# A change to a kernel

A Trainium2 kernel in raw Bass. Each change is traced through the code before it is run; then its result is given, and at the end why.

## The inputs

From the reference program:

~~~python
D_MODEL = 2048
BATCH = 1
SEQ = 1024
DEPTH = 1
CHUNK = 64
D_MIX = D_MODEL
EPS = 1e-6
A_WIDTH = D_MIX // 4
A_GROUPS = 4
A_GDIM = A_WIDTH // A_GROUPS
A_BLOCK = 128
B_HEAD_DIM = 64
B_HEADS = (D_MIX // 2) // B_HEAD_DIM
B_KV_HEADS = 4
B_GQA = B_HEADS // B_KV_HEADS
B_WIDTH = B_HEADS * B_HEAD_DIM
B_KV_WIDTH = B_KV_HEADS * B_HEAD_DIM
WINDOW = 128
WIN_CHUNKS = WINDOW // CHUNK
BAND = WIN_CHUNKS * CHUNK
C_WIDTH = D_MIX - A_WIDTH - B_WIDTH
POOL_SIZES = (2, 4, 8, 16)
C_GROUPS = 4
C_GDIM = C_WIDTH // C_GROUPS
REL_BUCKETS = 32
REL_MAX_DIST = 128
IN_SIZES = (A_WIDTH, A_WIDTH, A_WIDTH,
            B_WIDTH, B_KV_WIDTH, B_KV_WIDTH, B_WIDTH,
            C_WIDTH, C_WIDTH)
D_IN = A_WIDTH * 3 + B_WIDTH * 2 + B_KV_WIDTH * 2 + C_WIDTH * 2
kernel_name = "hybrid_gmlp_swa_pool_streaming_encoder"
_drawn_inputs = setup_inputs
def setup_inputs(seed: int = 0) -> dict:
    key = jax.random.key(seed)
    ks = jax.random.split(key, 13)
    f32 = jnp.float32
    n = lambda k, shape: jax.random.normal(k, shape, dtype=f32)
    return {
        "x": n(ks[0], (BATCH, SEQ, D_MODEL)),
        "norm_g": 1.0 + 0.1 * n(ks[1], (DEPTH, D_MODEL)),
        "w_in": n(ks[2], (DEPTH, D_MODEL, D_IN)) * D_MODEL ** -0.5,
        "a_ln_g": 1.0 + 0.1 * n(ks[3], (DEPTH, A_WIDTH)),
        "a_ln_b": 0.1 * n(ks[4], (DEPTH, A_WIDTH)),
        "a_w_s": n(ks[5], (DEPTH, A_GROUPS, A_BLOCK, A_BLOCK)) * A_BLOCK ** -0.5,
        "a_b_s": 1.0 + 0.1 * n(ks[6], (DEPTH, A_GROUPS, A_BLOCK)),
        "b_sinks": n(ks[7], (DEPTH, B_HEADS)),
        "rel_bias": 0.5 * n(ks[8], (REL_BUCKETS, B_HEADS)),
        "c_w_pool": n(ks[9], (DEPTH, C_GROUPS, C_GDIM, C_GDIM)) * C_GDIM ** -0.5,
        "c_scale": 1.0 + 0.1 * n(ks[10], (DEPTH, C_WIDTH)),
        "w_out": n(ks[11], (DEPTH, D_MIX, D_MODEL)) * D_MIX ** -0.5,
        "final_g": 1.0 + 0.1 * n(ks[12], (D_MODEL,)),
    }
def setup_inputs(seed=0):
    import zlib
    import numpy as np
    out = dict(_drawn_inputs(seed))
    spreads = {}
    factors = {'a_ln_g': 3.791,
     'a_ln_b': 3.707,
     'a_b_s': 2.991,
     'b_sinks': 33.159,
     'rel_bias': 3.246,
     'c_scale': 2.752}
    for name, (base, spread) in spreads.items():
        noise = np.random.default_rng([zlib.crc32(name.encode()), seed]).standard_normal(out[name].shape)
        drawn = base * np.exp(spread * noise) if base else spread * noise
        out[name] = __import__('jax').numpy.asarray(drawn.astype(out[name].dtype))
    for name, factor in factors.items():
        out[name] = (out[name] * factor).astype(out[name].dtype)
    return out
~~~

## The kernel

This version passes the check below. Parts that the changes do not touch are left out, as marked.

~~~python
import math
from contextlib import ExitStack
import numpy as np
import concourse.bass as bass
from concourse import mybir
ALU = mybir.AluOpType
ACT = mybir.ActivationFunctionType
AX = mybir.AxisListType
F32 = mybir.dt.float32
F32R = mybir.dt.float32r
P = 128
SEQ, D = 1024, 2048
HALVES = 2
HS = SEQ // HALVES
ST = HS // P
KT = D // P
# ... lines 17 to 26 left out
PAIRS = 7
PAIR_F, PAIR_TA, PAIR_TB, PAIR_C, PAIR_A, PAIR_O = range(6)
PRODUCTS = 7
STEPS = 2 * PRODUCTS
CHUNKS = PAIRS * STEPS
TOTAL = CHUNKS
# ... lines 33 to 39 stand in the diff
FIRST = (Q_A11, Q_A12, Q_S3, Q_S2, Q_S1, Q_S4, Q_A22)
ORDERS = (FIRST, EARLY, LATE, LATE, EARLY, EARLY, EARLY)
def step(p, g):
    return STEPS * p + g
def early(p):
    return ORDERS[p] is not LATE
FIRST_BLOCKS = ((B11, B21, B12),) + tuple((B21, B11, B12) if early(p) else (B11, B12, B22) for p in range(1, PAIRS))
BUFS = [(0, 1, 2)]
# ... lines 48 to 60 left out
    for before in range(p):
# ... lines 62 to 81 left out
PIECE_AT = tuple(step(PAIR_TA, 8) + m for m in range(16)) + tuple(step(PAIR_TB, 11) + m for m in range(16))
PIECE_OF = {t: m for m, t in enumerate(PIECE_AT)}
# ... lines 84 to 88 left out
SUM_S3 = {3: (0, 1, 2, 3), 4: (4, 5, 6, 7)}
SUM_S2 = {5: (0, 1, 2, 3), 6: (4, 5, 6, 7)}
# ... lines 91 to 107 stand in the diff
    return STEPS + n
M_ORDER = (0, 1, 2, 3, 4, 5, 6, 7, 12, 13, 14, 15, 9, 11, 8, 10)
# ... lines 110 to 120 left out
def stage_table():
    stored, table, items, sums = [0] * STAGES, {}, 0, 0
    for t, kind, i, pairs in JOBS:
        before = tuple(stored)
        if kind == "m":
            stored[pairs[0]] += 16
        elif kind == "s":
# ... lines 128 to 149 left out
def build(nc, x, x_t, w_b, norm_g, ln_g, ln_b, w_s, b_s, sinks, rel_bias, one_hot, inv_count, w_pool,
# ... lines 151 to 157 left out
    with ExitStack() as ctx:
# ... lines 159 to 162 left out
        def place(name, shape, dt=F32, offset=None):
            size = 4 * int(np.prod(shape[1:]))
            if offset is None:
                offset = at[0]
                at[0] += size
            assert offset % 32 == 0 and offset + size <= base + 4 * arena_floats, name
            return nc.alloc_sbuf_tensor_at(name, shape, dt, offset=offset)
# ... lines 170 to 173 left out
        def sem(name):
            return ctx.enter_context(nc.semaphore(name))
        kb = 2048
# ... lines 177 to 184 left out
        at_x1 = at[0]
# ... lines 186 to 188 left out
        at_ln = at[0]
# ... lines 190 to 193 left out
        at_k = at[0]
# ... lines 195 to 205 left out
        probs = place("probs", [P, HIST + HS])
        at_pt = at[0]
        probs_t = place("probs_t", [P, HS])
        rstd_row = [place(f"rstd_row{h}", [P, HS]) for h in range(HALVES)]
        diagonal = [row[:].rearrange("p (t i) -> p t i", t=ST) for row in rstd_row]
        at_stage = at[0]
        stage = place("stage", [P, 4, HS], F32R)
        stage_b = place("stage_b", [P, 4, HS], F32R, offset=at_raw)
        k2_hi = place("k2_hi", [P, HS], F32R, offset=at_probs)
        k2_lo = place("k2_lo", [P, HS], F32R, offset=at_pt)
        v2 = place("v2", [P, ST, P], offset=at_q)
        Wb = [[place(f"w_b{b}{c}", [P, GW], offset=at_op + (16 * c + 4 * b) * kb) for c in range(2)] for b in range(3)]
        def quad(name, offset):
            return place(name, [P, 4, HS], offset=offset)
        at_a = (at_op + 12 * kb, at_op + 28 * kb, at_x1, at_x1 + 4 * kb)
        at_b = (at_raw, at_raw + 4 * kb, at_va, at_ln)
        y11 = [quad("kv11", at_b[0]), quad("ta11", at_a[0]), quad("tb11", at_b[0]), quad("tc11", at_a[3]), quad("tg11", at_b[2]),
               quad("o11", at_a[1]), quad("u11", at_b[0])]
        y12 = [quad("va12", at_b[1]), quad("ta12", at_a[1]), quad("tb12", at_b[1]), quad("tc12", at_a[1]), quad("tg12", at_k),
# ... lines 225 to 227 left out
        y22 = [quad("va22", at_stage), quad("ta22", at_a[3]), quad("tb22", at_b[3]), quad("tc22", at_a[0]), quad("tg22", at_bias),
               quad("o22", at_a[2]), quad("u22", at_b[3])]
        x_quads = {"a11": [quad(f"xa{h}", at_x1 + 4 * h * kb) for h in range(2)],
                   "a12": [quad(f"xb{h}", at_a[h]) for h in range(2)],
                   "a21": [quad("xc0", at_ln), quad("xc1", at_k + 8 * kb)],
# ... lines 233 to 240 stand in the diff
        stages = (stage[:, 0:2, :], stage[:, 2:4, :], stage_b[:, 0:2, :], stage_b[:, 2:4, :],
                  stage_c[:, 0:2, :], stage_c[:, 2:4, :])
        q_tiles = ((y11[PAIR_TA], y21[PAIR_TA]), (y12[PAIR_TB], y22[PAIR_TB]))
        q_lo = tuple(tuple(place(f"q_lo{b}{h}", [P, 4, HS], F32R, offset=at_q_lo) for h, at_q_lo in enumerate(pair))
                     for b, pair in enumerate(((at_a[0], at_a[2]), (at_b[1], at_b[3]))))
        q_gates = ((y12[PAIR_TA], y22[PAIR_TA]), (y11[PAIR_TB], y21[PAIR_TB]))
        q_from = (((PAIR_TA, Q_A11), (PAIR_TA, Q_A22)), ((PAIR_TB, Q_S4), (PAIR_TB, Q_S1)))
# ... lines 248 to 250 left out
        pool_x = place("pool_x", [P, HIST + HS], offset=at_raw)
        pool_a = place("pool_a", [P, HIST + HS], offset=at_raw + 4 * 528)
        pool_b = place("pool_b", [P, HIST + HS], offset=at_raw + 8 * 528)
        aux = place("aux", [P, HS], offset=at_q)
        mixed_0 = place("mixed_0", [P, 4, HS], offset=at_a[1])
        mixed_1 = place("mixed_1", [P, 4, HS], offset=at_b[1])
        final_g_sb = place("final_g_sb", [P, D], offset=at_v)
        residual = place("residual", [P, ST, 512], offset=at_stage)
        norm_g_sb = sb("norm_g_sb", [P, KT])
        minus_g_sb = sb("minus_g_sb", [P, KT])
# ... lines 261 to 304 left out
        def sum_tiles(r):
            first, second = ((y11[PAIR_TA], y21[PAIR_TA]), (y12[PAIR_TB], y22[PAIR_TB]), c_out, a_out)[r // 2]
            j = 2 * (r % 2)
            return first[:, j, :], first[:, j + 1, :], second[:, j, :], second[:, j + 1, :]
        def m_tile(n):
            kt = M_ORDER[n]
            return (y11[PAIR_TA], y12[PAIR_TB], a_out[0], c_out[0])[kt // 4][:, kt % 4, :]
# ... lines 312 to 324 left out
        norm_g_loaded = sem("norm_g_loaded")
        a11_loaded = [sem(f"a11_loaded{i}") for i in range(KB)]
        a12_loaded, a21_loaded, a22_loaded = ([sem(f"{a}_loaded{h}") for h in range(2)] for a in ("a12", "a21", "a22"))
        bank_done = [sem(f"bank_done{i}") for i in range(ST)]
        f_hi_done, f_lo_done = sem("f_hi_done"), sem("f_lo_done")
# ... lines 330 to 336 stand in the diff
        table_made = sem("table_made")
        root_done, rstd_done, diagonal_made = sem("root_done"), sem("rstd_done"), sem("diagonal_made")
        rows_made, rows_copied = sem("rows_made"), sem("rows_copied")
# ... lines 340 to 348 left out
        sgu_ready, mixed_done = sem("sgu_ready"), sem("mixed_done")
        mixed_saved, mixed_loaded = sem("mixed_saved"), [sem(f"mixed_loaded{h}") for h in range(HALVES)]
# ... lines 351 to 379 left out
        def wait_stored(eng, kind, i, after=True, pairs=range(STAGES)):
# ... lines 381 to 390 left out
        def _(sp):
            def load_first(n, part):
                sp.dma_start(Wb[BUFS[0][0]][n][:, 512 * part:512 * part + 512],
                             w_b[0, FIRST_BLOCKS[0][0], n, :, 512 * part:512 * part + 512]
                             ).then_inc(first_loaded[4 * n + part], 16)
            def load_a11(r):
                sp.dma_start(a11[r][:], x_t[0, r]).then_inc(a11_loaded[r], 16)
            def load_quad(name, h, done):
                half, k0 = {"a12": (0, KB), "a21": (1, 0), "a22": (1, KB)}[name]
                sp.dma_start(x_quads[name][h][:], x_t[half, k0 + 4 * h:k0 + 4 * h + 4].rearrange("k p s -> p k s")
                             ).then_inc(done[h], 16)
            def save_first(n):
                for k in range(4):
                    q, i, hi, lo = first_slot(n, k)
                    sp.wait_ge(f_lo_done, first_index(n, k))
                    sp.dma_start(x_parts[q, i].rearrange("p h s -> p (h s)"),
# ... lines 407 to 418 stand in the diff
                for dst, src in ((rel_sb[:], rel_bias), (one_hot_sb[:], one_hot), (sink_sb[:], rows(sinks, HEADS)),
                                 (inv_sb[:].rearrange("p g i -> p (g i)"), rows(inv_count, 4 * HIST)),
# ... lines 421 to 427 stand in the diff
                    sp.dma_start(dst, src).then_inc(ln_loaded, 16)
            def save_table():
# ... lines 430 to 439 left out
            def save_mixed(half):
                sp.wait_ge(mixed_done, 4 * half + 4)
# ... lines 442 to 474 left out
            def load_s(n):
# ... lines 476 to 480 left out
                if n == STEPS * PAIR_O + 1:
                    wait_stored(sp, "m", 13)
                if n == STEPS * PAIR_O + 3:
                    wait_stored(sp, "m", 15)
                if n == STEPS * PAIR_O + 4:
                    wait_stored(sp, "t", 3)
                if n == STEPS * PAIR_O + 5:
                    wait_stored(sp, "t", 7)
                for k in range(4):
# ... lines 490 to 494 left out
                    if n < STEPS + 2:
# ... lines 496 to 499 left out
            def load_w(buf, p, block_of, c):
                sp.dma_start(Wb[buf][c][:], w_b[p, block_of, c]).then_inc(w_loaded[buf][c], 16)
# ... lines 502 to 505 left out
            def pair_loads(n):
                p, j = divmod(n, STEPS)
                first, second, third = BUFS[p]
# ... lines 509 to 515 stand in the diff
                            sums_done(p, 5 + c)
                            load_w(first, p, B22, c)
                            split_done(n)
                            load_w(third, p, B21, c)
                        if j == 10 + c:
                            sums_done(p, 7 + c)
                            load_w(third, p + 1, FIRST_BLOCKS[p + 1][0], c)
                        if j == 11 + c:
                            split_done(10 + c)
                            load_w(first, p + 1, FIRST_BLOCKS[p + 1][1], c)
                        if j == 13:
                            split_done(12 + c)
                            load_w(second, p + 1, FIRST_BLOCKS[p + 1][2], c)
                    elif early(p):
                        if j == c:
                            split_done(n)
                            load_w(first, p, B22, c)
                        if j == 6 + c:
                            split_done(n)
                            load_w(third, p, B12, c)
                        if j == 9 + c:
                            sums_done(p, 5 + c)
                            load_w(first, p, B21, c)
                        if following and j == 10 + c:
                            split_done(n)
                            load_w(third, p + 1, FIRST_BLOCKS[p + 1][0], c)
# ... lines 542 to 574 left out
            def second_values():
# ... lines 576 to 579 left out
                sp.dma_start(v_prev[0:64, 1:HALVES * ST, :], v_second[64:128, 0:HALVES * ST - 1, :]
                             ).then_inc(v2_loaded, 16)
            def result_loads(n):
                p, j = divmod(n, STEPS)
                if n == STEPS * PAIR_A + 5:
# ... lines 585 to 589 left out
                if n == STEPS * PAIR_A + 7:
# ... lines 591 to 594 left out
                if n == STEPS * PAIR_A + 13:
                    sp.wait_ge(a_done, 1)
                    sp.dma_start(y11[PAIR_O][:], x_rows(0, 0)).then_inc(first_res_loaded, 16)
                if n == STEPS * PAIR_O + 2:
                    sp.wait_ge(a_done, 2)
                    sp.dma_start(final_g_sb[:], rows(final_g, D)).then_inc(final_g_loaded, 16)
                if n == STEPS * PAIR_O + 8:
                    sp.dma_start(y11[PAIR_O + 1][:], x_rows(0, 2)).then_inc(first_res_loaded, 16)
                if p >= PAIR_O:
                    i = 3 * (p - PAIR_O)
                    for k, (at_step, m, c) in enumerate(((6, 0, 1), (9, 1, 1), (12, 1, 0))):
                        if j == at_step:
# ... lines 607 to 615 stand in the diff
            second, third = BUFS[0][1:]
            load_w(second, 0, FIRST_BLOCKS[0][1], 0)
            load_quad("a12", 0, a12_loaded)
            save_first(0)
            load_w(second, 0, FIRST_BLOCKS[0][1], 1)
            load_quad("a12", 1, a12_loaded)
# ... lines 622 to 650 stand in the diff
                    if n == AT_SGU[half][1] + 2:
                        save_mixed(half)
                if J == PIECE_AT[15] + 1:
                    second_keys()
                if J == PIECE_AT[15] + 3:
# ... lines 656 to 663 stand in the diff
                                              (2, y11[PAIR_O + 1], y_normed, 4), (3, y12[PAIR_O + 1], y_normed, 8)):
                        sp.wait_ge(done, count)
# ... lines 666 to 677 left out
        def _(pool):
            settled = [0]
            def settle(ins):
                settled[0] += 1
                ins.then_inc(pool_settled, 1)
                pool.wait_ge(pool_settled, settled[0])
            pool.memset(ones[:], 1.0).then_inc(consts_set, 1)
            pool.memset(eps_sb[:], EPS).then_inc(consts_set, 1)
            settle(pool.memset(ident[:], 0.0))
# ... lines 687 to 697 left out
        def _(sc):
# ... lines 699 to 742 left out
            def first_hi(n, k):
                q, i, hi, lo = first_slot(n, k)
                src, scale = first_source(q, i)
                if q == Q_A12:
                    sc.wait_ge(a12_loaded[i // 4], 16)
                elif q == Q_A11:
                    sc.wait_ge(a11_loaded[i], 16)
                elif q == Q_S2:
                    sc.wait_ge(s2_made, i + 1)
                elif q == Q_S1:
                    sc.wait_ge(s1_made, i + 1)
                elif q == Q_S4:
                    sc.wait_ge(s4_made, i + 1)
                elif q == Q_S3:
                    sc.wait_ge(s3_made, i + 1)
                else:
                    sc.wait_ge(a22_scaled, i + 1)
                if n >= 2:
                    if k < 3:
                        sc.wait_ge(s_free, 3 * (n - 2) + k + 1)
                    else:
                        sc.wait_ge(group_done, n - 2 + 1)
                    sc.wait_ge(f_saved[i], 16 * (n // 2))
                if scale is None:
                    sc.activation(hi, src[:], ACT.Copy).then_inc(f_hi_done, 1)
                else:
                    sc.activation(hi, src[:], ACT.Copy, scale=scale).then_inc(f_hi_done, 1)
            def scale_a22(r):
# ... lines 771 to 777 stand in the diff
                sc.wait_ge(consts_set, 3)
                sc.wait_ge(rows_squared, ST * (half + 1))
                sc.activation(root_row[:, half, :], ssq_x[:, ST * half:ST * half + ST], ACT.Sqrt, bias=eps_sb[:],
                              scale=1.0 / D).then_inc(root_done, 1)
            def copy_rows(half):
                sc.wait_ge(rows_made, half + 1)
                sc.activation(rstd_row[half][:], E[1], ACT.Copy).then_inc(rows_copied, 1)
            def keys_values(half):
                sc.wait_ge(rstd_done, half + 1)
                sc.wait_ge(f_lo_done, 4 * STEPS)
                if half == 1:
                    sc.wait_ge(v2_saved, 16)
                for st in range(ST):
                    if half == 0:
                        sc.wait_ge(y11_summed, st + 1)
                    else:
                        sc.wait_ge(y_added, added(PAIR_F, Q_A22, st))
# ... lines 795 to 804 left out
            def va_out(half):
                sc.wait_ge(rstd_done, half + 1)
                for st in range(ST):
                    sc.wait_ge(y_added, added(PAIR_F, (Q_S4, Q_S1)[half], st))
# ... lines 809 to 856 left out
            def copy_first(p, sts):
                if p == PAIR_TA:
                    sc.wait_ge(f_lo_done, 4 * STEPS)
# ... lines 860 to 878 left out
            def copy_s3(sts):
                for st in sts:
                    wait_chain(sc, bank_done, group_done, ORDERS[PAIR_F].index(Q_S3), st)
                    sc.activation(y21[PAIR_F][:, st, :], N[st][:], ACT.Copy).then_inc(u_copied, 1)
            def copy_u(p, sts):
                if p == PAIR_TA:
                    sc.wait_ge(rows_squared, ROW_TILES)
# ... lines 886 to 894 left out
            def copies_of(J, before):
                pp, jj = divmod(J - 1 if before else J, STEPS)
                sts = (ST - 1,) if before else range(ST - 1)
                if jj % 2 == 1:
# ... lines 899 to 905 left out
                    if q == Q_S2 and early(pp) and pp > PAIR_F and before:
# ... lines 907 to 926 left out
            def exponentials(m):
# ... lines 928 to 930 left out
                for b in range(4):
                    part = logits[:, b, :]
                    sc.activation(part, part, ACT.Exp, bias=minus_max[:, b:b + 1], accum_out=row_sum[:, b:b + 1]
# ... lines 934 to 944 stand in the diff
                    copies_of(J, True)
                if J == 0:
                    for k in range(4):
                        split_hi(1, (k,))
                        first_hi(1, k)
                elif J + 1 < TOTAL:
# ... lines 951 to 961 stand in the diff
                for half in range(HALVES):
                    if J == AT_ROOT[half]:
                        row_roots(half)
                    if J == AT_TURN[half] + 1:
                        keys_hi(half)
                    if J == AT_ROWS[half] + 1:
                        copy_rows(half)
                    if J == AT_KV[half]:
                        keys_values(half)
                    if J == AT_GELU[half]:
                        va_out(half)
                    if J == AT_STATS[half]:
# ... lines 974 to 980 left out
                was_p, was_j = divmod(J - 1, STEPS)
                if J >= 2 * STEPS:
# ... lines 983 to 986 left out
                for n, (t, tile, rstd, fn) in enumerate(GATES):
# ... lines 988 to 1011 left out
        def _(ve):
            settled = [0]
            def settle(ins):
                settled[0] += 1
                ins.then_inc(dve_settled, 1)
                ve.wait_ge(dve_settled, settled[0])
# ... lines 1018 to 1024 left out
            def first_lo(n, k):
                q, i, hi, lo = first_slot(n, k)
                src, scale = first_source(q, i)
                ve.wait_ge(f_hi_done, first_index(n, k))
                if scale is None:
                    ve.tensor_tensor(lo, src[:], hi.bitcast(F32), ALU.subtract).then_inc(f_lo_done, 1)
                else:
                    ve.scalar_tensor_tensor(out=lo, in0=src[:], scalar=scale, in1=hi.bitcast(F32), op0=ALU.mult,
                                            op1=ALU.subtract).then_inc(f_lo_done, 1)
# ... lines 1034 to 1045 stand in the diff
            def sum_s4(r):
                ve.scalar_tensor_tensor(out=a12[r][:], in0=a12[r][:], scalar=gain(Q_S4, r), in1=a11[r][:],
                                        op0=ALU.mult, op1=ALU.subtract).then_inc(s4_made, 1)
            def row_norms(half):
# ... lines 1050 to 1052 left out
                settle(ve.tensor_scalar(score_scale[:, half, :], rstd_col[:, half, :], DH ** -0.5, None, ALU.mult))
                ve.wait_ge(consts_set, 3)
                ve.tensor_tensor(diagonal[half], ident[:].unsqueeze(1).broadcast_to([P, ST, P]),
                                 rstd_col[:, half, :].unsqueeze(2).broadcast_to([P, ST, P]), ALU.mult
# ... lines 1057 to 1064 left out
            def previous_values():
# ... lines 1066 to 1068 left out
                ve.tensor_copy(v_prev[0:64, 1:HALVES * ST, :], v[64:128, 0:HALVES * ST - 1, :]).then_inc(v_ready, 1)
# ... lines 1070 to 1087 left out
            def mixed(half, j):
                ve.wait_ge(sgu_ready, 4 * half + j + 1)
                ve.tensor_tensor(va[half][:, :, P * j:P * j + P],
                                 SGU_BANKS[half][j][:].rearrange("p (b i) -> p b i", b=4),
                                 b_s_sb[:, j, :].unsqueeze(1).broadcast_to([P, 4, P]), ALU.add).then_inc(mixed_done, 1)
# ... lines 1093 to 1124 left out
            def weight_sums(n):
# ... lines 1126 to 1135 left out
                elif early(p):
# ... lines 1137 to 1156 left out
            def first_of_y21(p):
                if p == PAIR_TB:
                    ve.wait_ge(k_turned, 4)
# ... lines 1160 to 1166 stand in the diff
                elif p == PAIR_C:
                    wait_stored(ve, "t", 1)
                elif p == PAIR_A:
                    ve.wait_ge(pool_ready, 8)
                elif p == PAIR_O:
                    wait_stored(ve, "t", 5)
                else:
                    wait_stored(ve, "t", 7)
            def add_chain(p, q, sts):
# ... lines 1176 to 1178 left out
                for st in sts:
# ... lines 1180 to 1194 left out
                        add(y11[p], st, y11[p])
                    elif q == Q_S2:
# ... lines 1197 to 1204 stand in the diff
                        elif early(p):
                            ve.wait_ge(y_added, added(p, Q_S2, st))
# ... lines 1207 to 1212 left out
                    elif q == Q_S4:
                        ve.wait_ge(y_added, added(p, Q_S1, st))
                        add(y12[p], st, y12[p])
                    elif q == Q_S3:
# ... lines 1217 to 1225 left out
                    else:
                        ve.wait_ge(y_added, added(p, Q_S1 if p == PAIR_F else Q_S3, st))
                        add(y21[p], st, y21[p])
            def sum_y11(st):
                ve.wait_ge(first_copied, first_copies(PAIR_F, st))
                ve.wait_ge(p1_copied, p1_copies(PAIR_F, st))
                ve.tensor_tensor(y11[PAIR_F][:, st, :], y11[PAIR_F][:, st, :], y12[PAIR_F][:, st, :], ALU.add
                                 ).then_inc(y11_summed, 1)
            def sum_y21(st):
                ve.wait_ge(u_copied, u_copies(PAIR_F, st))
                ve.wait_ge(y_added, added(PAIR_F, Q_S2, st))
# ... lines 1237 to 1253 left out
            def weigh(i):
# ... lines 1255 to 1258 left out
                ve.tensor_tensor(y[:], y[:], final_g_sb[:, 512 * c:512 * c + 512].unsqueeze(1).broadcast_to([P, ST, 512]),
                                 ALU.mult).then_inc(y_weighed, 1)
            def scale_rows(n):
                tile, rstd = GATES[n][1:3]
                ve.wait_ge(rows_copied, HALVES)
# ... lines 1264 to 1291 left out
            def pool_gate(u):
# ... lines 1293 to 1296 left out
                ve.scalar_tensor_tensor(out=tile, in0=E[1], scalar=c_scale_sb[:, j:j + 1], in1=tile,
                                        op0=ALU.mult, op1=ALU.mult).then_inc(c_done, 1)
            def softmax_scores(m):
# ... lines 1300 to 1308 left out
                for c in range(2):
                    rows = slice(64 * c, 64 * c + 64)
# ... lines 1311 to 1322 left out
                ve.tensor_scalar(minus_max[:], row_max[:], -1.0, None, ALU.mult).then_inc(shifted, 1)
# ... lines 1324 to 1328 left out
            def values_out(m):
# ... lines 1330 to 1333 left out
                ve.tensor_tensor(q_tiles[blk][half][:, i % 4, at:at + 256], O_bank[:, 0:256],
                                 q_gates[blk][half][:, i % 4, at:at + 256], ALU.mult).then_inc(o_evac, 1)
            def softmax_norm(m):
                ve.wait_ge(exp_done, 4 * m + 4)
                scores = logits[:, :, 0:P]
                settle(ve.reciprocal(row_inv[:], row_sum[:]))
                ve.tensor_tensor(scores, scores, row_inv[:].unsqueeze(2).broadcast_to([P, 4, P]),
                                 ALU.mult).then_inc(p_ready, 1)
            def finish_first():
# ... lines 1343 to 1348 left out
                for y in (y11[PAIR_O + 1], y12[PAIR_O + 1]):
                    for st in range(ST):
                        ve.tensor_scalar(y[:, st, :], y[:, st, :], rstd_y[0][:, st:st + 1], None, ALU.mult
# ... lines 1352 to 1357 left out
            def second_norm(st, count):
                ve.wait_ge(y_inverted, count)
                for y, c in ((y22[PAIR_O + 1], 3), (y21[PAIR_O + 1], 2)):
                    ve.scalar_tensor_tensor(out=y[:, st, :], in0=y[:, st, :], scalar=rstd_y[1][:, st:st + 1],
# ... lines 1362 to 1373 stand in the diff
                if n > 0 and j % 2 == 0:
                    was_p, was = divmod(n // 2 - 1, PRODUCTS)
                    add_chain(was_p, ORDERS[was_p][was], (ST - 1,))
                if n == 0:
                    for k in range(4):
                        split_lo(1, (k,))
                        first_lo(1, k)
                if 0 < n < STEPS - 1:
                    if n <= 8:
                        weight_sums(n)
                    for r in SUM_S3.get(n, ()):
                        sum_s3(r)
                    for r in SUM_S2.get(n, ()):
                        sum_s2(r)
                    for r in SUM_S1.get(n, ()):
                        sum_s1(r)
                    for r in SUM_S4.get(n, ()):
                        sum_s4(r)
                    split_lo(J + 1)
                    for k in range(4):
                        first_lo(n + 1, k)
# ... lines 1395 to 1402 left out
                if STEPS <= J + 1 < TOTAL:
# ... lines 1404 to 1406 left out
                for k, gate in enumerate(GATES):
# ... lines 1408 to 1410 left out
                    values_out(PIECE_OF[J - 3])
                if J - 1 in PIECE_OF:
# ... lines 1413 to 1419 stand in the diff
                    settle(ve.memset(w_s_sb[64:128, :, 0:64], 0.0))
                for half in range(HALVES):
                    if J == AT_ROOT[half]:
                        row_norms(half)
                    if J == AT_TURN[half] + 1:
                        keys_lo(half)
                    if J == AT_STATS[half]:
                        layer_stats(half)
                    if J == AT_NORM[half][0]:
# ... lines 1429 to 1431 left out
                    if J == AT_NORM[half][1]:
                        layer_norm(half, 2)
                        layer_norm(half, 3)
                    for k in range(2):
# ... lines 1436 to 1442 stand in the diff
                    pool_gate(u)
                if 0 <= u + 1 < 8:
                    pool_half(u + 1)
                if J == step(PAIR_A, 7):
                    ve.wait_ge(mixed_loaded[0], 16 * 4)
                    ve.wait_ge(y_gated, 7)
                    settle(ve.tensor_tensor(mixed_0[:], mixed_0[:], y11[PAIR_A][:], ALU.mult))
                if J == step(PAIR_A, 10):
                    ve.wait_ge(y_gated, 8)
                    ve.tensor_tensor(a_out[0][:], a_out[0][:], mixed_0[:], ALU.mult).then_inc(a_done, 1)
                if J == step(PAIR_A, 13):
                    ve.wait_ge(mixed_loaded[1], 16 * 4)
                    ve.wait_ge(y_gated, 9)
                    settle(ve.tensor_tensor(a_out[1][:], a_out[1][:], mixed_1[:], ALU.mult))
                if J == step(PAIR_O, 0):
                    ve.wait_ge(y_gated, 10)
                    ve.tensor_tensor(a_out[1][:], a_out[1][:], y21[PAIR_A][:], ALU.mult).then_inc(a_done, 1)
# ... lines 1460 to 1465 left out
                for k, t in enumerate((8, 11, 13)):
                    if p >= PAIR_O and j == t:
                        add_residual(p, k)
                for i, t in enumerate((step(PAIR_O, 5), step(PAIR_O, 11), step(PAIR_O, 13), step(PAIR_O + 1, 1),
# ... lines 1470 to 1485 left out
        def _(pe):
# ... lines 1487 to 1497 left out
                pe.matmul(E[0][0:HEADS, 0:REL], rel_sb[:], one_hot_sb[:], start=True, stop=True).then_inc(table_made, 1)
# ... lines 1499 to 1505 stand in the diff
                pe.wait_ge(k_scaled, ST * (half + 1))
# ... lines 1507 to 1512 left out
            def bank_free(n, st):
# ... lines 1514 to 1519 left out
                elif q == Q_A11:
                    pe.wait_ge(p1_copied, p1_copies(p, st))
                elif q == Q_S3 and p == PAIR_F:
# ... lines 1523 to 1525 left out
            def operand_ready(n, k):
                b = 4 * n + k
                if n < STEPS:
                    pe.wait_ge(f_lo_done, first_index(n, k))
# ... lines 1530 to 1599 left out
            def scores(m):
# ... lines 1601 to 1603 left out
                if m == 0:
                    pe.wait_ge(k_lo_done, 4)
                    pe.wait_ge(mixed_done, 2 * ST)
# ... lines 1607 to 1610 left out
                for tl in range(2):
                    at = P * (2 * tp + tl)
                    q0 = HS * half + at
                    for k, (q_part, k_part) in enumerate(((q_hi, k_hi), (q_hi, k_lo), (tile_lo, k_hi))):
                        for a in range(2):
                            rows = slice(64 * a, 64 * a + 64)
# ... lines 1617 to 1619 left out
            def transpose(m):
                pe.wait_ge(p_ready, m + 1)
                if m == 0:
                    pe.wait_ge(mixed_done, 2 * ST)
# ... lines 1624 to 1628 left out
            def values(m):
# ... lines 1630 to 1637 left out
                for tl in range(2):
                    st = ST * half + 2 * tp + tl
                    for a in range(2):
                        d, at = slice(64 * a, 64 * a + 64), (2 * tl + a) * P
                        for c, vals in enumerate((v_prev, v)):
                            mm = pe.matmul(O_bank[64 * a:64 * a + 64, P * tl + 64 * c:P * tl + 64 * c + 64],
                                           vals[:, st, d], probs_t[:, at + 64 * c:at + 64 * c + 64],
                                           start=True, stop=True)
                mm.then_inc(o_ready, 1)
# ... lines 1647 to 1660 stand in the diff
                mm.then_inc(sgu_ready, 1)
            def pool_map(u):
# ... lines 1663 to 1669 left out
            for J in range(TOTAL):
                if J == TOTAL - 2:
                    last_product()
                elif J == 0:
                    warm_up()
                    first_step()
                elif J < TOTAL - 2:
# ... lines 1677 to 1685 left out
                for half in range(HALVES):
# ... lines 1687 to 1748 left out
~~~

## The check

Each version is built for the chip and then run in the instruction-level simulator with its race detector on. The run must end, and the outputs must be finite and agree with the reference within bounds. A version can fail by a data race, a semaphore race, a deadlock, NaN or inf, wrong values, a read of memory that it has not written, or a refusal by the build. The simulator fills memory that was never written with NaN and refuses most reads of bytes that still belong to an earlier tile.

## Change 1, to the kernel above

~~~diff
--- before.py
+++ after.py
@@ -33,7 +33,7 @@
 Q_A12, Q_A11, Q_S2, Q_S1, Q_S4, Q_S3, Q_A22 = range(PRODUCTS)
 B11, B12, B21, B22 = range(4)
 KB = KT // 2
-WARM_UP = 20
+WARM_UP = 16
 S_SLOTS = 8
 EARLY = (Q_A12, Q_A11, Q_S2, Q_S1, Q_S4, Q_S3, Q_A22)
 LATE = (Q_A11, Q_S2, Q_S3, Q_S1, Q_S4, Q_A12, Q_A22)
@@ -91,17 +91,16 @@
 SUM_S1 = {7: (0, 1, 2, 3), 8: (4, 5, 6, 7)}
 SUM_S4 = {9: (0, 1, 2, 3), 10: (4, 5, 6, 7)}
 ROW_TILES = HALVES * ST
-ROWS_LOADED = {10: (0, 1), 11: (2, 3), 13: (4, 5), 15: (6, 7)}
-ROWS_SQUARED = {12: (0, 1), 13: (2, 3), 15: (4, 5), 17: (6, 7)}
-AT_ROOT = (13, 17)
-AT_ROWS = (14, 20)
-AT_KV = (14, 18)
-AT_TURN = (15, 19)
+ROWS_LOADED = {5: 0, 6: 1, 7: 2, 8: 3, 9: 4, 10: 5, 11: 6, 12: 7}
+AT_ROOT = (10, 14)
+AT_ROWS = (12, 16)
+AT_KV = (13, 17)
+AT_TURN = (14, 18)
 AT_TABLE = 8
-AT_GELU = (14, 18)
-AT_STATS = (15, 19)
-AT_NORM = ((16, 17), (19, 20))
-AT_SGU = ((18, 19), (20, 21))
+AT_GELU = (13, 15)
+AT_STATS = (14, 16)
+AT_NORM = ((15, 16), (17, 18))
+AT_SGU = ((17, 18), (19, 20))
 K_1 = (0, 2, 4, 6, 12, 14, 8, 10)
 K_2 = (1, 3, 5, 7, 13, 15, 9, 11)
 def s2(n):
@@ -233,8 +232,9 @@
                    "a22": [quad(f"xd{h}", at_k + 4 * h * kb) for h in range(2)]}
         a11, a12, a21, a22 = ([x_quads[name][r // 4][:, r % 4, :] for r in range(KB)]
                               for name in ("a11", "a12", "a21", "a22"))
-        row_tile = [place(f"rows{t}", [P, D], offset=((at_ln, at_k + 8 * kb), (at_x1, at_x1 + 4 * kb))[min(t // 2, 1)][t % 2])
-                    for t in range(ROW_TILES)]
+        row_homes = (at_stage, at_ln, at_k + 8 * kb, at_x1, at_x1 + 4 * kb)
+        row_buffers = [place(f"rows{i}", [P, D], offset=home) for i, home in enumerate(row_homes)]
+        row_tile = [row_buffers[max(t - ST + 1, 0)] for t in range(ROW_TILES)]
         kv = (y11[PAIR_F], y21[PAIR_F])
         va = (y12[PAIR_F], y22[PAIR_F])
         stage_c = place("stage_c", [P, 4, HS], F32R, offset=at_b[3])
@@ -330,7 +330,7 @@
         f_saved = [sem(f"f_saved{i}") for i in range(S_SLOTS)]
         a22_scaled, s3_made, s2_made, s1_made, s4_made = (sem("a22_scaled"), sem("s3_made"), sem("s2_made"),
                                                           sem("s1_made"), sem("s4_made"))
-        rows_loaded, rows_squared = [sem(f"rows_loaded{i}") for i in range(4)], sem("rows_squared")
+        rows_loaded, rows_squared = [sem(f"rows_loaded{i}") for i in range(5)], sem("rows_squared")
         ln_loaded = sem("ln_loaded")
         consts_loaded, consts_set = sem("consts_loaded"), sem("consts_set")
         table_copied, table_stored, bias_loaded = sem("table_copied"), sem("table_stored"), sem("bias_loaded")
@@ -407,12 +407,14 @@
                                  s_ring[:, i, :, :].bitcast(F32).rearrange("p h s -> p (h s)")).then_inc(f_saved[i], 16)
             def load_rows(t):
                 if t == 0:
+                    sp.wait_ge(f_lo_done, 20)
+                elif t < ST:
+                    sp.wait_ge(rows_squared, t)
+                elif t < ST + 2:
                     sp.wait_ge(f_lo_done, 40)
-                if t == 2:
+                else:
                     sp.wait_ge(s4_made, KB)
-                if t >= 4:
-                    sp.wait_ge(rows_squared, t - 1)
-                sp.dma_start(row_tile[t][:], x[P * t:P * t + P, :]).then_inc(rows_loaded[t if t < 4 else 2 + t % 2], 16)
+                sp.dma_start(row_tile[t][:], x[P * t:P * t + P, :]).then_inc(rows_loaded[max(t - ST + 1, 0)], 16)
             def rows(a, n):
                 return bass.AP(a.tensor, 0, [[0, P], [1, n]])
             def load_constants():
@@ -421,7 +423,7 @@
                                  (w_pool_sb[:].rearrange("p g i -> p (g i)"), w_pool), (c_scale_sb[:], c_scale)):
                     sp.dma_start(dst, src).then_inc(consts_loaded, 16)
             def load_layer_constants():
-                sp.wait_ge(rows_squared, 4)
+                sp.wait_ge(rows_squared, 5)
                 for dst, src in ((ln_g_sb[:], rows(ln_g, 512)), (ln_b_sb[:], rows(ln_b, 512)),
                                  (w_s_sb[:].rearrange("p g i -> p (g i)"), w_s),
                                  (b_s_sb[:].rearrange("p g i -> p (g i)"), rows(b_s, 512))):
@@ -509,7 +511,7 @@
                 following = p + 1 < PAIRS
                 for c in range(2):
                     if p == PAIR_F:
-                        if j == 1 + c:
+                        if j == c:
                             split_done(2 + c)
                             load_w(second, p, B22, c)
                         if j == 8 + c:
@@ -607,9 +609,9 @@
                             if i + k > 0:
                                 sp.wait_ge(res_added, i + k)
                             sp.dma_start(residual[:], x_rows(m, 2 * (p - PAIR_O) + c)).then_inc(res_loaded, 16)
-            load_first(0, 0)
             sp.dma_start(norm_g_sb[:], norm_g).then_inc(norm_g_loaded, 16)
             load_a11(0)
+            load_first(0, 0)
             for r in range(1, KB):
                 load_first(r // 4, r % 4)
                 load_a11(r)
@@ -622,29 +624,26 @@
             for n in range(CHUNKS):
                 J = n
                 save_jobs(J)
+                if n in ROWS_LOADED:
+                    load_rows(ROWS_LOADED[n])
                 if n < STEPS - 1:
                     save_first(n + 1)
-                if n == 0:
-                    load_w(third, 0, FIRST_BLOCKS[0][2], 0)
-                    load_quad("a21", 0, a21_loaded)
+                if n < 2:
+                    load_w(third, 0, FIRST_BLOCKS[0][2], n)
+                    load_quad("a21", n, a21_loaded)
+                if n in (2, 3):
+                    load_quad("a22", n - 2, a22_loaded)
                 pair_loads(n)
-                if n == 1:
-                    load_w(third, 0, FIRST_BLOCKS[0][2], 1)
-                    load_quad("a21", 1, a21_loaded)
-                    load_quad("a22", 0, a22_loaded)
-                if n == 2:
-                    load_quad("a22", 1, a22_loaded)
                 if n == 5:
                     load_constants()
                 if n == AT_TABLE + 2:
                     save_table()
+                if n == 11:
+                    load_layer_constants()
                 if n == 14:
-                    load_layer_constants()
-                if n == 16:
                     sp.wait_ge(table_stored, 16)
+                    sp.wait_ge(rows_squared, 6)
                     load_bias(0)
-                for t in ROWS_LOADED.get(n, ()) if n < STEPS - 1 else ():
-                    load_rows(t)
                 for half in range(HALVES):
                     if n == AT_TURN[half] + 2:
                         save_keys_values(half)
@@ -656,8 +655,6 @@
                     second_values()
                 if STEPS <= n + 2 < CHUNKS:
                     load_s(n + 2)
-                for t in ROWS_LOADED.get(n, ()) if n >= STEPS - 1 else ():
-                    load_rows(t)
                 result_loads(n)
                 if n == CHUNKS - 2:
                     for c, y, done, count in ((0, y11[PAIR_O], y_scaled, 4), (1, y12[PAIR_O], y_scaled, 8),
@@ -771,7 +768,7 @@
                 sc.wait_ge(a22_loaded[r // 4], 16)
                 sc.activation(a22[r][:], a22[r][:], ACT.Copy, scale=gain(Q_A22, r)).then_inc(a22_scaled, 1)
             def square_rows(t):
-                sc.wait_ge(rows_loaded[t if t < 4 else 2 + t % 2], 16 * max(t // 2, 1))
+                sc.wait_ge(rows_loaded[max(t - ST + 1, 0)], 16 * (t + 1) if t < ST else 16)
                 sc.activation(row_tile[t][:], row_tile[t][:], ACT.Square, accum_out=ssq_x[:, t:t + 1]
                               ).then_inc(rows_squared, 1)
             def row_roots(half):
@@ -934,11 +931,10 @@
                                   ).then_inc(exp_done, 1)
             sc.wait_ge(consts_set, 1)
             sc.activation(root_ln[:], ones[:, 0:4], ACT.Copy).then_inc(act_warm, 1)
+            sc.wait_ge(norm_g_loaded, 16)
             for k in range(4):
+                first_hi(0, k)
                 split_hi(0, (k,))
-                if k == 0:
-                    sc.wait_ge(norm_g_loaded, 16)
-                first_hi(0, k)
             for J in range(TOTAL):
                 p, j = divmod(J, STEPS)
                 if 0 < J < 2 * STEPS:
@@ -951,11 +947,11 @@
                     split_hi(J + 1)
                 for r in SCALE_A22.get(J, ()):
                     scale_a22(r)
+                if J - 1 in ROWS_LOADED:
+                    square_rows(ROWS_LOADED[J - 1])
                 if 0 < J < STEPS - 1:
                     for k in range(4):
                         first_hi(J + 1, k)
-                for t in ROWS_SQUARED.get(J, ()):
-                    square_rows(t)
                 if J == AT_TABLE + 1:
                     sc.wait_ge(table_made, 1)
                     sc.activation(table_sb[:], E[0][0:HEADS, 0:REL], ACT.Copy).then_inc(table_copied, 1)
@@ -1034,12 +1030,10 @@
             def sum_s3(r):
                 ve.wait_ge(a21_loaded[r // 4], 16)
                 ve.tensor_tensor(a11[r][:], a11[r][:], a21[r][:], ALU.subtract).then_inc(s3_made, 1)
-                ve.wait_ge(s3_made, r + 1)
             def sum_s2(r):
                 ve.wait_ge(a22_scaled, r + 1)
                 ve.scalar_tensor_tensor(out=a11[r][:], in0=a11[r][:], scalar=minus_g_sb[:, r:r + 1], in1=a22[r][:],
                                         op0=ALU.mult, op1=ALU.add).then_inc(s2_made, 1)
-                ve.wait_ge(s2_made, r + 1)
             def sum_s1(r):
                 ve.scalar_tensor_tensor(out=a21[r][:], in0=a21[r][:], scalar=norm_g_sb[:, r:r + 1], in1=a22[r][:],
                                         op0=ALU.mult, op1=ALU.add).then_inc(s1_made, 1)
@@ -1160,7 +1154,9 @@
                 else:
                     wait_stored(ve, "t", 1)
             def first_of_y22(p):
-                if p == PAIR_TA:
+                if p == PAIR_F:
+                    ve.wait_ge(rows_squared, ST)
+                elif p == PAIR_TA:
                     ve.wait_ge(rows_squared, ROW_TILES)
                 elif p == PAIR_TB:
                     ve.wait_ge(mixed_done, 2 * ST)
@@ -1197,8 +1193,7 @@
                         ve.wait_ge(p1_copied, p1_copies(p, st))
                         add(y12[p], st, y12[p])
                     elif q == Q_S1:
-                        if p > PAIR_F:
-                            first_of_y22(p)
+                        first_of_y22(p)
                         if p == PAIR_F:
                             ve.wait_ge(y21_summed, st + 1)
                             add(y22[p], st, y21[p])
@@ -1362,12 +1357,11 @@
                                             in1=final_g_sb[:, 512 * c:512 * c + 512], op0=ALU.mult, op1=ALU.mult
                                             ).then_inc(y_normed, 1)
             settle(ve.memset(hist[:], 0.0))
+            ve.wait_ge(norm_g_loaded, 16)
+            settle(ve.tensor_scalar(minus_g_sb[:], norm_g_sb[:], -1.0, None, ALU.mult))
             for k in range(4):
+                first_lo(0, k)
                 split_lo(0, (k,))
-                if k == 0:
-                    ve.wait_ge(norm_g_loaded, 16)
-                    settle(ve.tensor_scalar(minus_g_sb[:], norm_g_sb[:], -1.0, None, ALU.mult))
-                first_lo(0, k)
             for n in range(CHUNKS):
                 J = n
                 p, j = divmod(n, STEPS)
@@ -1413,7 +1407,7 @@
                     softmax_norm(PIECE_OF[J - 1])
                 if n > 8:
                     weight_sums(n)
-                if J == 16:
+                if J == 14:
                     ve.wait_ge(ln_loaded, 16 * 4)
                     ve.memset(k_hi[:, 0:CHUNK].bitcast(F32), 0.0)
                     ve.memset(k_lo[:, 0:CHUNK].bitcast(F32), 0.0)
@@ -1436,7 +1430,7 @@
                         if J == AT_SGU[half][k] + 1:
                             mixed(half, 2 * k)
                             mixed(half, 2 * k + 1)
-                if J == AT_ROWS[1] + 1:
+                if J == AT_KV[1] + 2:
                     previous_values()
                 u = J - POOL_AT
                 if 0 <= u < 8:
@@ -1499,7 +1493,7 @@
             def row_factors(half):
                 pe.wait_ge(diagonal_made, half + 1)
                 if half == 1:
-                    pe.wait_ge(mixed_done, ST)
+                    pe.wait_ge(rows_copied, 1)
                 pe.matmul(E[1], ones[:], rstd_row[half][:], start=True, stop=True
                           ).then_inc(rows_made, 1)
             def turn_keys(half):
@@ -1647,14 +1641,14 @@
             def sgu(half, j):
                 pe.wait_ge(ln_done, ST * (half + 1))
                 if half == 0 and j < 2:
-                    pe.wait_ge(rows_copied, 1)
+                    pe.wait_ge(rows_copied, HALVES)
                     pe.wait_ge(table_copied, 1)
                 elif half == 0:
                     pe.wait_ge(mixed_done, j - 1)
                 elif j < 2:
                     pe.wait_ge(k_lo_done, 4)
                 else:
-                    pe.wait_ge(rows_copied, HALVES)
+                    pe.wait_ge(mixed_done, ST)
                 for st in range(ST):
                     mm = pe.matmul(SGU_BANKS[half][j][:, P * st:P * st + P], va[half][:, st, P * j:P * j + P],
                                    w_s_sb[:, j, :], start=True, stop=True)
~~~

### Trace

Step 1. Hunks in order.
- WARM_UP 20 to 16: fewer warm-up matmuls.
- Schedule: row loads at 5..12, AT_ROOT (10,14), AT_ROWS (12,16), AT_KV (13,17), AT_TURN (14,18), AT_GELU (13,15), AT_STATS (14,16), AT_NORM ((15,16),(17,18)), AT_SGU ((17,18),(19,20)).
- row_tile: rows 0-3 share `at_stage`; rows 4-7 go to `at_ln`, `at_k + 8 * kb`, `at_x1`, `at_x1 + 4 * kb`. rows_loaded has five semaphores.
- load_rows and load_layer_constants: new waits.
- pair_loads: second-buffer reload at j == c.
- sp start: norm_g and a11[0] go first. sp loop: row loads precede save_first; a21, a22, layer constants and bias are moved.
- square_rows: new wait; called when J - 1 is in ROWS_LOADED.
- ACT and DVE prologues: first before split, norm_g wait first.
- sum_s3, sum_s2: trailing waits dropped.
- first_of_y22: PAIR_F branch, now called for pair F.
- DVE memsets at 14; previous_values at 19.
- PE: row_factors(1) waits rows_copied 1; sgu waits swapped.

Step 2. The dropped waits. sum_s3 writes a11[r], and sum_s2 reads a11[r] on the same engine. The Trainium skill's VectorE page warns that the pipeline drain does not make a same-engine read-after-write safe. Is another wait left between them? At n=3, sum_s3(0..3) is followed by first_lo(4,k), which waits `f_hi_done`. ACT's first_hi(4,k) waited `s3_made, i + 1`. So chunk 4's waits carry s3_made 4 back to DVE before sum_s2 at n=5. r=4..7 follow through chunk 5. For sum_s4 at n=9, reading a11 from sum_s2, chunks 6 and 7 (Q_S2) do the same. The removed waits are covered.

Step 3. Rows 0-3 in one buffer. Load t waits `rows_squared, t`, so load 1 follows square 0. The square waits are 16, 32, 48, 64 on rows_loaded[0], with only one load in flight each time, so no increment can stand in for another. Rows 4-7 have a semaphore each and wait 16. Clean.

Step 4. Who else holds `at_stage` in pair F? `quad("va22", at_stage)` is y22[PAIR_F]. Its first printed writer is the Q_S1 add, `add(y22[p], st, y21[p])`. FIRST puts Q_S1 at index 4, steps 8 and 9, so the write is at n=9. first_of_y22 now runs for pair F and waits `rows_squared, ST`. Row 3 is loaded at sp n=8 and squared at ACT J=9, before first_hi(10), so that wait can be met. `residual` and `stage` share the address; residual is a pair-O load, and the other use of `stage` sits in left-out lines.

Step 5. Rows 4 and 5 lie on a21 (`xc0` at `at_ln`, `xc1` at `at_k + 8 * kb`). The last reader of a21 is chunk 9, and `f_lo_done, 40` is ten chunks of four. Rows 6 and 7 lie on a11, whose last reader is sum_s4; `s4_made, KB` is 8. TA's printed writers over `at_x1` wait `rows_squared, ROW_TILES` in copy_u and first_of_y22.

Step 6. Constants after row 4: `rows_squared, 5` means rows 0..4 are squared, which frees `at_ln`. Bias waits for 6, which frees row 5. Where these constants live is in left-out lines, but the counts match the homes.

Step 7. Can sp block the engines it waits for? At n=6, load_rows(1) needs square 0 at ACT J=6, which comes after split_hi(7). save_first(7), in the same trip, needs first_hi(7) from later in J=6, so the row wait asks for less. The same holds for n=7 and n=8. n=11 waits s4_made 8, produced at DVE n=10; save_first(11) has already passed that trip's sums. Layer constants at n=11 need the square of row 4 at J=10. Bias at n=14 needs row 5's square at J=11. No cycle shows.

Step 8. Weight reload at j == c. At n=0 sp waits split_done(2), produced in J=1, which needs second c=0 and chunk 1, all issued before the loop. Third c=0 is issued before the wait. Third c=1 formerly also followed split_done(2), so it gains no new obstacle. The overwrite of second c=0 waits split_done(2), so old weights are read before the overwrite to the extent that they were before.

At n=1, third c=1 and a21[1] precede split_done(3). a22[0] is now issued after save_first(3), and a22[1] after save_first(4). scale_a22 stands before first_hi(J+1), so r<4 must be scaled no earlier than J=3 and r>=4 no earlier than J=4. `SCALE_A22` is left out. sum_s2 at n=5 and 6 needs the results only then, so room exists; this stays an open risk of deadlock.

Step 9. Prologue. norm_g is loaded first. ACT and DVE both wait for it before scale operands are read, and minus_g is settled. a11[0] and the first weights still load in sp order with their own semaphores. The per-chunk count order of f_hi_done and f_lo_done is unchanged.

Step 10. Row statistics. row_roots(0) at J=10 needs rows_squared 4, reached at J=9; half 1 at J=14 needs 8, reached at J=13 (row 7 loaded at n=12). row_norms follow on DVE at 10 and 14. row_factors(0) at PE 12 feeds copy_rows(0) at ACT 13. va_out(0) at 13 needs Q_S4's last tile, added at DVE n=12. keys_values(0) needs f_lo_done 56, complete at n=12, and y11_summed from pair F's first products; its call site is left out. va_out(1) at 15 has rstd_done 2 from n=14. keys_values(1) at 17 needs v2_saved; save_keys_values(0) is at sp n=16, the same one-trip gap as before.

Step 11. PSUM bank E[1]. row_factors(1) at 16 overwrites it after `rows_copied, 1`, when ACT has read it. sgu(0, j<2) now waits rows_copied 2, so the second read is over too. ACT does copy_rows(1) at J=17 before keys_values(1), and PE's same-trip wait at 17 matches the former one at 21. sgu(0, 2..3) waits mixed_done 1 and 2. sgu(1, j>=2) needs the half-0 readers finished: mixed_done 4 states that. sgu(1, j<2) keeps k_lo_done 4, from keys_lo at DVE 19. Bank ownership survives the reordering.

Step 12. Layer norm. ln constants are waited on at J=14, ahead of layer_stats(0) in that trip. The memset of k_hi and k_lo at 14 comes after chunk 13's f_hi wait at n=12, which in ACT's order also follows row 5's square. ln_done 4 is reached at 16 for sgu at 17, and 8 at 18 for sgu at 19. previous_values at 19 follows keys_values(1) at 17; its own waits are left out.

Step 13. Weighing: every new overlap carries a matching count. The riskiest access is va22's write over rows 0-3, closed by `ve.wait_ge(rows_squared, ST)`. Remaining doubt lies in SCALE_A22 (deadlock) and the unseen waits of previous_values. The forecast is a pass.

Verdict before the run: it passes the check (chance of passing: 75 in 100).

### Result

The version passed the check. It also gave the right result on a Trainium2 chip.

## Why change 1 passed

A near version deadlocked:

~~~text
DeadlockException: Deadlock detected!
simulate(): machine quiescent with 25 timeline(s) still parked — deadlock:
  core 0 I-1398: parked on SemWait { wait: SyncWait { sync_type: semaphore, id: 170, ant_name: Some("k2_saved"), wait_mode: sem_ge_imm, wait_value: Some(64), wait_reg: None }, receive_overhead_ns: 35 }
  core 0 I-1913: parked on SemWait { wait: SyncWait { sync_type: semaphore, id: 162, ant_name: Some("rows_made"), wait_mode: sem_ge_imm, wait_value: Some(2), wait_reg: None }, receive_overhead_ns: 8 }
[cut]
~~~

From that version to this one:

~~~diff
--- before.py
+++ after.py
@@ -1431,5 +1431,5 @@
                             mixed(half, 2 * k)
                             mixed(half, 2 * k + 1)
-                if J == AT_ROWS[1] + 1:
+                if J == AT_KV[1] + 2:
                     previous_values()
                 u = J - POOL_AT
@@ -1494,5 +1494,5 @@
                 pe.wait_ge(diagonal_made, half + 1)
                 if half == 1:
-                    pe.wait_ge(mixed_done, ST)
+                    pe.wait_ge(rows_copied, 1)
                 pe.matmul(E[1], ones[:], rstd_row[half][:], start=True, stop=True
                           ).then_inc(rows_made, 1)
@@ -1642,5 +1642,5 @@
                 pe.wait_ge(ln_done, ST * (half + 1))
                 if half == 0 and j < 2:
-                    pe.wait_ge(rows_copied, 1)
+                    pe.wait_ge(rows_copied, HALVES)
                     pe.wait_ge(table_copied, 1)
                 elif half == 0:
@@ -1649,5 +1649,5 @@
                     pe.wait_ge(k_lo_done, 4)
                 else:
-                    pe.wait_ge(rows_copied, HALVES)
+                    pe.wait_ge(mixed_done, ST)
                 for st in range(ST):
                     mm = pe.matmul(SGU_BANKS[half][j][:, P * st:P * st + P], va[half][:, st, P * j:P * j + P],
~~~

The place most easily broken is the second use of `E[1]`. With `AT_ROWS = (12, 16)` and `AT_SGU = ((17, 18), (19, 20))`, `row_factors(1)` now comes on the tensor engine before any `sgu` of half 0; the call sites on that engine are left out, so this order is read from the schedule constants and from the printed `copy_rows` and `mixed` calls.

The near version kept `pe.wait_ge(mixed_done, ST)` there. `mixed_done` reaches 4 only through `mixed(0, j)`, which waits `sgu_ready`, raised by matmuls that the same engine issues at 17 and 18. It would wait for its own later work. The message fits: I-1913 is parked on `rows_made` >= 2, the wait printed in `copy_rows(1)`, and the second `rows_made` increment comes from that blocked matmul. The `k2_saved` wait of I-1398 is likely downstream; its code is not printed.

This version waits `pe.wait_ge(rows_copied, 1)`, which the scalar engine meets at step 13. The order is turned round to match: `sgu(0, j < 2)` waits `rows_copied, HALVES`, met by `copy_rows(1)` at step 17, and `sgu(1, j >= 2)` waits `mixed_done, ST`, met by half 0's evacuations. That these banks are shared is likely; `SGU_BANKS` is left out.

The rule comes from the code: a wait must not need an increment that follows only from later instructions of the same queue. The PSUM page's rule to guard by bank explains the moved waits.

The trace in hindsight. Step 11 decided it: it took up the changed waits around `E[1]` and found the counts that order them. It tested the bank's reuse and the `rows_copied` 2 wait, but did not say that the old `mixed_done` wait would have hung at 16.

Step 10's "its call site is left out" is false if it means `keys_values`: `if J == AT_KV[half]:` followed by `keys_values(half)` is printed, giving 13 and 17. It is true of `sum_y11`, which raises `y11_summed`. Of `keys_values`, only part of the body is left out.

Step 8 left `SCALE_A22` open as a possible deadlock; the passing run settles that for this version. Steps 4, 6 and 12 also leaned on left-out lines: the other use of `stage`, the homes of the constants, and the waits of `previous_values`.

To carry over. When a schedule change moves one user of a PSUM bank ahead of another, check that each guard now waits for the user that comes earlier in the new order, and that no wait depends on later instructions of its own queue.
